# A change to a kernel

A Trainium2 kernel in raw Bass. Each change is traced through the code before it is run; then its result is given, and at the end why.

## The inputs

From the reference program:

~~~python
D_MODEL = 1024
BATCH = 1
SEQ = 256
DEPTH = 2
D_FF = 2816
RWKV_HEADS = 8
RWKV_HEAD_DIM = 64
RWKV_WIDTH = RWKV_HEADS * RWKV_HEAD_DIM
RWKV_DECAY_RANK = 32
RWKV_A_RANK = 32
RWKV_GATE_RANK = 96
MLSTM_HEADS = 4
MLSTM_HEAD_DIM = 128
MLSTM_WIDTH = MLSTM_HEADS * MLSTM_HEAD_DIM
MLSTM_CONV = 4
MLSTM_CHUNK = 128
RWKV_COLS = 3 * RWKV_WIDTH + RWKV_DECAY_RANK + RWKV_A_RANK + RWKV_GATE_RANK
MLSTM_COLS = 4 * MLSTM_WIDTH + 2 * MLSTM_HEADS
GATE_COLS = 2 * D_MODEL
N_IN = RWKV_COLS + MLSTM_COLS + GATE_COLS
RMS_EPS = 1e-6
RWKV_GN_EPS = 64e-5
MLSTM_NORM_EPS = 1e-5
L2_EPS = 1e-12
kernel_name = 'hybrid_rwkv7_mlstm_macaron_adaln'
~~~

The reference program's inputs, by name, type and shape:

~~~text
x: float32 [1, 256, 1024]
c: float32 [1, 1024]
ada_w: float32 [2, 1024, 9216]
ada_b: float32 [2, 9216]
norm_g: float32 [2, 3, 1024]
ffn_w_in: float32 [2, 2, 1024, 5632]
ffn_w_out: float32 [2, 2, 2816, 1024]
mix_w_in: float32 [2, 1024, 5800]
rwkv_mu: float32 [2, 1696]
rwkv_w0: float32 [2, 512]
rwkv_w_up: float32 [2, 32, 512]
rwkv_a0: float32 [2, 512]
rwkv_a_up: float32 [2, 32, 512]
rwkv_g_up: float32 [2, 96, 512]
rwkv_k_k: float32 [2, 512]
rwkv_k_a: float32 [2, 512]
rwkv_r_k: float32 [2, 8, 64]
rwkv_ln_g: float32 [2, 512]
rwkv_ln_b: float32 [2, 512]
mlstm_conv_w: float32 [2, 4, 1024]
mlstm_conv_b: float32 [2, 1024]
mlstm_gate_b: float32 [2, 8]
mlstm_ln_g: float32 [2, 512]
branch_w_rwkv: float32 [2, 512, 1024]
branch_w_mlstm: float32 [2, 512, 1024]
mix_w_out: float32 [2, 1024, 1024]
final_g: float32 [1024]
~~~

## The kernel

This version passes the check below. Parts that the changes do not touch are left out, as marked.

~~~python
from contextlib import ExitStack
import numpy as np
import concourse.bass as bass
from concourse import mybir
F32 = mybir.dt.float32
ALU = mybir.AluOpType
ACT = mybir.ActivationFunctionType
AXX = mybir.AxisListType.X
P = 128
D = 1024
KT = D // P
T = 256
TT = T // P
DEPTH = 2
FF = 2816
NC = FF // P
# ... lines 17 to 47 left out
UNITS = 2
# ... lines 49 to 60 left out
DECAY = float(np.exp(-0.5))
# ... lines 62 to 66 left out
R_ADA, R_NORM, ROWS_A = 0, 72, 96
RB_MU, RB_MUWA, RB_MUG, RB_W0, RB_A0, RB_KK, RB_KA, RB_RK, RB_LNG, RB_LNB = 0, 12, 13, 14, 18, 22, 26, 30, 34, 38
RB_CW, RB_CB, RB_MLG, RB_BI, RB_BF, ROWS_B = 42, 74, 82, 86, 87, 88
N_PARAM_DMAS = 20
class Steps:
    def __init__(self, name, numbers, sem):
        self.name, self.sem = name, sem
        self.known = numbers.get(name)
        self.numbers = numbers
# ... lines 76 to 85 stand in the diff
    def close(self):
        self.numbers[self.name] = self.labels
    def at(self, l, label):
        if self.known is None:
            return self.sem, 1
        return self.sem, self.known[(l, label)]
    def last(self, l=None):
        return self.sem, self.count
def trunk(nc, numbers, x_in, c_in, ada_w, ada_b, norm_g, ffn_w_in, ffn_w_out, mix_w_in, rwkv_mu, rwkv_w0,
          rwkv_w_up, rwkv_a0, rwkv_a_up, rwkv_g_up, rwkv_k_k, rwkv_k_a, rwkv_r_k, rwkv_ln_g, rwkv_ln_b,
          conv_w, conv_b, gate_b, mlstm_ln_g, branch_r, branch_m, w_out, final_g, out):
    with ExitStack() as ctx:
        def sb(name, shape):
            return ctx.enter_context(nc.sbuf_tensor(name, shape, F32))
        def sem(name):
            return ctx.enter_context(nc.semaphore(name))
        def view(flat, *shape):
            names = "abcd"[:len(shape)]
            return flat.rearrange("p (" + " ".join(names) + ") -> p " + " ".join(names),
                                  **dict(zip(names, shape)))
        x = sb("x", [P, KT, T])
        xn = sb("xn", [P, TT, D])
        hT = sb("hT", [P, KT, T])
# ... lines 109 to 113 left out
        mod = sb("mod", [P, 72])
        mod_next = sb("mod_next", [P, 16])
        gate_c = sb("gate_c", [P, KT])
# ... lines 117 to 124 stand in the diff
        rows_b = sb("rows_b", [P, P])
        par_a = sb("par_a", [P, P])
# ... lines 127 to 130 left out
        ident = sb("ident", [P, P])
        ones = sb("ones", [P, T])
# ... lines 133 to 139 left out
        eps = sb("eps", [P, 4])
        raw = sb("raw", [P, 12, T + 1])
# ... lines 142 to 152 left out
        arena = sb("arena", [P, 16128])
# ... lines 154 to 160 left out
        hid = carve(2, T)
        sil = carve(2, T)
# ... lines 163 to 192 left out
        h_s = view(xt_flat[:, 256:640], 6, 64)
        d_in, d_ex, d_neg, d_end = (view(p2_flat, 4, T)[:, n, :] for n in range(4))
# ... lines 195 to 201 stand in the diff
        branch_gates = view(arena[:, 0:1024], 2, 2, T)
        merged = view(xn[:, :, :].rearrange("p a b -> p (a b)"), KT, T)
        yn_r = xn[:, :, 0:512]
        yn_m = xn[:, :, 512:1024]
        ps = ctx.enter_context(nc.psum_tensor("ps", [P, 8, 512], F32))
        def quad(b):
            return view(ps[:, b, :], 4, P)
        def duo(b):
            return view(ps[:, b, :], 2, T)
        slot_full = [sem(f"slot_full{s}") for s in range(SLOTS)]
        slot_free = sem("slot_free")
        ada_full = [sem(f"ada_full{s}") for s in range(2)]
        first_full = [sem(f"first_full{s}") for s in range(6)]
# ... lines 215 to 217 left out
        g_full = sem("g_full")
        params_full = sem("params_full")
        stored = sem("stored")
        gu_ready = sem("gu_ready")
        sil_ready = sem("sil_ready")
        hid_ready = sem("hid_ready")
        PE = Steps("pe_done", numbers, sem("pe_done"))
        DV = Steps("dve_done", numbers, sem("dve_done"))
        AC = Steps("act_done", numbers, sem("act_done"))
        PO = Steps("pool_done", numbers, sem("pool_done"))
        def slot_of(l, use):
            return (l * USES + use) % SLOTS
        def landed(l, use):
            u = l * USES + use
            return slot_full[u % SLOTS], 16 * sum(FILL[n % USES] for n in range(u % SLOTS, u + 1, SLOTS))
        def freed(l, use):
            return slot_free, l * USES + use - SLOTS + 1
# ... lines 235 to 241 stand in the diff
        @block.sync
        def _(sp):
            def chunk(l, half, c):
                use = half * (NC + N_MIX) + c
                slot, col = slot_of(l, use), c * P
                if l or use >= SLOTS:
                    sp.wait_ge(*freed(l, use))
# ... lines 249 to 255 left out
            def ffn(l, half):
                for c in range(NC):
                    chunk(l, half, c)
            sp.dma_start(rows_c[:, :], c_in.rearrange("a (k p) -> (a k) p", p=P)).then_inc(c_full, 16)
            sp.dma_start(xn[:, :, :], x_in.rearrange("b (t p) d -> p (b t) d", p=P)).then_inc(x_full, 16)
            for u in range(2, 8):
                sp.dma_start(ada_first[:, u - 2], ada_rows(0, u // UNITS * BLOCK, u % UNITS))\
                  .then_inc(first_full[u - 2], 16)
            for l in range(DEPTH):
# ... lines 265 to 267 left out
                for b, pieces in enumerate(PROJ):
                    use = NC + b
                    slot, wide = slot_of(l, use), sum(w for _, w in pieces)
                    sp.wait_ge(*freed(l, use))
                    dst = view(ring[:, slot, 0:8 * wide], 8, wide)
# ... lines 273 to 277 left out
                for ct in range(KT):
                    use = NC + N_PROJ + ct
                    slot, cols = slot_of(l, use), slice(ct * P, ct * P + P)
                    sp.wait_ge(*freed(l, use))
# ... lines 282 to 289 left out
                for n in range(N_OUT):
                    use = NC + N_PROJ + N_MERGE + n
                    slot = slot_of(l, use)
                    sp.wait_ge(*freed(l, use))
                    sp.dma_start(view(ring[:, slot, 0:2048], 8, 256),
# ... lines 295 to 306 stand in the diff
        @block.gpsimd
        def _(po):
            def fill(tile, value, label=None):
                if PO.last(None)[1]:
                    po.wait_ge(*PO.last(None))
                po.memset(tile, value).then_inc(*PO.step(label))
            def keep(tile, op, base, pattern, cm, other, label=None):
                po.wait_ge(*PO.last(None))
                po.affine_select(out=tile, in_=tile, compare_op=op, fill=other, base=base,
                                 pattern=pattern, channel_multiplier=cm).then_inc(*PO.step(label))
# ... lines 317 to 357 left out
            for n in (2, 1):
                po.wait_ge(*PO.last(None))
                po.tensor_tensor(mask_n[:, n, :], mask_n[:, n, :], mask_n[:, n - 1, :], ALU.subtract)\
                  .then_inc(*PO.step("constants" if n == 1 else None))
            for l in range(DEPTH):
                for half in range(2):
                    for n, (layer, col) in enumerate(ada_blocks(l, half)):
                        for h in range(UNITS):
                            u = (ADA_BEFORE[l, half] + n) * UNITS + h
                            po.wait_ge(ada_done, 4 * units_summed(u - 2))
                            unit(layer, col, u)
            PO.close()
        @block.scalar
# ... lines 371 to 399 stand in the diff
                ll = slice(l, l + 1)
                params = (
                    (rows_a[R_ADA:R_ADA + 72, :], rows(ada_b[ll, :])),
                    (rows_a[R_NORM:R_NORM + 24, :], norm_g[ll, :, :].rearrange("a n (r p) -> (a n r) p", p=P)),
                    (rows_b[RB_MU:RB_MU + 12, :], rows(rwkv_mu[ll, 0:C_WA])),
                    (rows_b[RB_MUWA:RB_MUWA + 1, 0:64], rwkv_mu[ll, C_WA:C_G]),
                    (rows_b[RB_MUG:RB_MUG + 1, 0:96], rwkv_mu[ll, C_G:C_Q]),
                    (rows_b[RB_W0:RB_W0 + 4, :], rows(rwkv_w0[ll, :])),
                    (rows_b[RB_A0:RB_A0 + 4, :], rows(rwkv_a0[ll, :])),
                    (rows_b[RB_KK:RB_KK + 4, :], rows(rwkv_k_k[ll, :])),
                    (rows_b[RB_KA:RB_KA + 4, :], rows(rwkv_k_a[ll, :])),
                    (rows_b[RB_RK:RB_RK + 4, :], rwkv_r_k[ll, :, :].rearrange("a (r h) n -> (a r) (h n)", h=2)),
                    (rows_b[RB_LNG:RB_LNG + 4, :], rows(rwkv_ln_g[ll, :])),
                    (rows_b[RB_LNB:RB_LNB + 4, :], rows(rwkv_ln_b[ll, :])),
                    (rows_b[RB_CW:RB_CW + 32, :], conv_w[ll, :, :].rearrange("a w (r p) -> (a w r) p", p=P)),
                    (rows_b[RB_CB:RB_CB + 8, :], rows(conv_b[ll, :])),
                    (rows_b[RB_MLG:RB_MLG + 4, :], rows(mlstm_ln_g[ll, :])),
                    (rows_b[RB_BI:RB_BI + 1, 0:4], gate_b[ll, 0:4]),
                    (rows_b[RB_BF:RB_BF + 1, 0:4], gate_b[ll, 4:8]),
                    (up_wa[0:32, 0, :], rwkv_w_up[ll, :, :].rearrange("a r n -> (a r) n")),
                    (up_wa[32:64, 1, :], rwkv_a_up[ll, :, :].rearrange("a r n -> (a r) n")),
                    (up_g[:, :], rwkv_g_up[ll, :, :].rearrange("a r n -> (a r) n")),
                )
# ... lines 423 to 429 stand in the diff
                    act(x[:, 4 * n:4 * n + 4, t * P:t * P + P], quad(2 * t + n), ACT.Copy, f"x {t} {n}")
# ... lines 431 to 444 stand in the diff
                act(raw_wa[:, 1:T + 1], ps[0:64, 6, 0:256], ACT.Copy)
                act(raw_g[:, 1:T + 1], ps[0:96, 6, 256:512], ACT.Copy, "low rank")
# ... lines 447 to 474 left out
                ac.wait_ge(*PE.at(l, "k turned"))
                ac.wait_ge(*DV.at(l, "cols_m"))
                for h in range(NH):
                    act(wk[:, h, :], quad(5)[:, h, :], ACT.Copy, "wk" if h == 3 else None,
                        scale=cols_m[:, 16 + h:17 + h])
# ... lines 480 to 484 left out
                for g in range(2):
                    for q in range(2):
# ... lines 487 to 491 left out
                        act(aa, ps[:, 4, 256:512], ACT.Sigmoid, f"sigmoids {p}",
                            bias=par_b[:, RB_A0 + p:RB_A0 + p + 1])
                        act(sq, raw[:, 4 + p, 1:T + 1], ACT.Square, f"kk squared {p}",
                            scale=par_b[:, RB_KK + p:RB_KK + p + 1])
# ... lines 496 to 501 left out
                        for c in range(4):
                            act(d_end[:, 64 * c:64 * c + 64], cum[:, 64 * c:64 * c + 64], ACT.Exp,
                                scale=DECAY, bias=nle[:, c:c + 1])
                        act(pend[:, q, :], nle[:, :], ACT.Exp, f"decays {p}")
                        ac.wait_ge(*PE.at(l, f"turned {p} 0"))
                        act(v_tm[:, q, :, :], view(ps[:, 0, 0:256], 2, P), ACT.Copy)
                        act(az[:, 4 * q:4 * q + 4, 0:64], view(ps[:, 0, 256:512], 4, 64), ACT.Copy, f"turned {p} 0")
                        ac.wait_ge(*PE.at(l, f"turned {p} 1"))
# ... lines 510 to 513 left out
                    def copy(label, dst, bank):
                        for n in range(2):
                            ac.wait_ge(*PE.at(l, f"{label} {g} {n}"))
# ... lines 517 to 528 left out
                act(stat[:, 1, :], stat[:, 1, :], ACT.Sqrt, "r deviation", scale=1.0 / 64, bias=eps[:, 1:2])
                for ct in range(KT):
                    ac.wait_ge(*PE.at(l, f"gates {ct}"))
# ... lines 532 to 555 stand in the diff
            V = nc.vector
            def link(l, ins, label=None):
                ins.then_inc(*DV.step(label))
                dv.wait_ge(*DV.last(l))
            def free(ins, label=None):
                ins.then_inc(*DV.step(label))
            def ada_unit(u, sums, stage, full):
                dv.wait_ge(*full)
                dst = ada_acc[:, u // UNITS % 2, :]
                for k in range(4):
                    n, kk_ = 4 * sums + k, 4 * (u % UNITS) + k
                    if kk_ == 0:
                        V.tensor_scalar(dst, stage[:, 0, :], cond[:, 0:1], None, ALU.mult).then_inc(ada_done, 1)
                    else:
                        dv.wait_ge(ada_done, n)
                        V.scalar_tensor_tensor(dst, stage[:, k, :], cond[:, kk_:kk_ + 1], dst,
                                               ALU.mult, ALU.add).then_inc(ada_done, 1)
            def ada_block(u, sums, place, label):
                dv.wait_ge(ada_done, 4 * (sums + 1))
                link(None, V.transpose(ada_turn[:, :], ada_acc[:, u // UNITS % 2, :]))
                free(V.tensor_reduce(ada_red[:, place, :], view(ada_turn[:, :], 16, 32), AXX, ALU.add), label)
            def ada_of_chunk(l, half, c):
                for n in units_of_chunk(l, half, c):
                    u = ADA_BEFORE[l, half] * UNITS + n
                    ada_unit(u, units_summed(u) - 1, ada_stage[:, u % 2], unit_landed(u))
                    if n % UNITS:
                        ada_block(u, units_summed(u) - 1, n // UNITS, f"ada {half} {n // UNITS}")
            def factors(l, name, gate, shift, factor, gain_rows):
                if gate is not None:
                    free(V.tensor_scalar(gate_c[:, :], mod[:, gate:gate + 8], factor, factor, ALU.mult, ALU.add),
# ... lines 586 to 606 stand in the diff
                    dv.wait_ge(*PE.at(l, f"Y {name} {b}"))
# ... lines 608 to 616 stand in the diff
                    V.tensor_tensor(hid[:, c % 2, :], sil[:, c % 2, :], ps[:, 4 + c % 2, 256:512], ALU.mult)\
                     .then_inc(hid_ready, 1)
                    ada_of_chunk(l, half, c)
                    if c == NC - 3:
                        dv.wait_ge(*PE.at(l, f"ada {half}"))
                        if half == 0:
                            link(l, V.tensor_tensor(mod[:, 16:40], ps[:, 7, 0:24], par_a[:, R_ADA + 16:R_ADA + 40],
                                                    ALU.add), "ada 0 read")
                            factors(l, "half 0", 16, 24, 0.5, R_NORM + 8)
                        else:
                            last = l + 1 == DEPTH
# ... lines 628 to 637 stand in the diff
                link(l, V.tensor_copy(par_b[:, 0:ROWS_B], ps[:, 7, 256:256 + ROWS_B]), label)
# ... lines 639 to 644 stand in the diff
            def head_norm(l, y4, groups, size, name):
                mean, var = stat[:, 0, 0:groups], stat[:, 1, 0:groups]
# ... lines 647 to 658 left out
                dv.wait_ge(*AC.at(l, name + " deviation"))
                link(l, V.reciprocal(var, var))
# ... lines 661 to 667 stand in the diff
                    ada_block(u, sums, u // UNITS, f"ada {u // UNITS}")
# ... lines 669 to 695 stand in the diff
                dv.wait_ge(*AC.at(l, "low rank"))
                shift(raw_wa[:, 1:T + 1], raw_wa[:, 0:T], par_b[0:64, RB_MUWA:RB_MUWA + 1], low_wa[:, :], None,
# ... lines 698 to 740 left out
                scale = float(P) ** -0.5
# ... lines 742 to 767 left out
                for g in range(2):
# ... lines 769 to 811 left out
                    def evac(label, n, dst, bank):
                        dv.wait_ge(*PE.at(l, f"{label} {g} {n}"))
                        free(V.tensor_copy(dst, quad(3 * n + bank)), f"{label} {g} {n}")
                    def grow(label, n):
                        dv.wait_ge(*PE.at(l, f"{label} {g} {n}"))
# ... lines 817 to 854 left out
                for p in range(4):
                    scratch = y_tmp[:, p % 2, :]
                    dv.wait_ge(*PE.at(l, f"y turned {p // 2}"))
# ... lines 858 to 863 left out
                for ct in range(KT):
# ... lines 865 to 867 left out
                    link(l, V.tensor_tensor(sg, sg, duo(6 + ct % 2), ALU.mult), f"merged {ct}")
# ... lines 869 to 890 stand in the diff
            def mm(out_, lhsT, rhs, start=True, stop=True, **kw):
                return nc.tensor.matmul(out_, lhsT, rhs, start=start, stop=stop, **kw)
# ... lines 893 to 906 stand in the diff
                red = ada_red[:, first:first + blocks, :].rearrange("p a (b c) -> p (a b) c", c=4)
                for b in range(4):
                    last = mm(ps[32 * b:32 * b + 32, bank, at:at + 4 * blocks], spread[:, :], red[:, :, b])
                last.then_inc(*PE.step(label))
            def params(label):
                turn(ps[:, 7, 128:128 + ROWS_A], rows_a[0:ROWS_A, :])
                turn(ps[:, 7, 256:256 + ROWS_B], rows_b[0:ROWS_B, :]).then_inc(*PE.step(label))
            def ffn(l, half, name, before):
                use0 = half * (NC + N_MIX)
                n0 = (2 * l + half) * NC
                def up(c):
                    w = view(ring[:, slot_of(l, use0 + c), 0:2048], 8, 2, P)
# ... lines 919 to 927 stand in the diff
                    last.then_inc(gu_ready, 1)
                def down(c):
                    w = view(ring[:, slot_of(l, use0 + c), 2048:3072], 8, P)
                    pe.wait_ge(hid_ready, n0 + c + 1)
                    for k in range(KT):
                        last = mm(duo(k // 2)[:, k % 2, :], w[:, k, :], hid[:, c % 2, :],
                                  start=(c == 0 and k % 2 == 0), stop=(c == NC - 1), skip_group_check=True)
                        if c == NC - 1 and k % 2:
                            last.then_inc(*PE.step(f"Y {name} {k // 2}"))
                    if c < NC - 1:
                        last.then_inc(slot_free, 1)
                up(0)
                up(1)
                down(0)
                for c in range(1, NC):
                    if c == NC - 3:
                        last_block = len(ada_blocks(l, half)) - 1 if half else 5
                        pe.wait_ge(*DV.at(l, f"ada {half} {last_block}"))
                        ada_columns(7, 0, 0, last_block + 1, f"ada {half}")
                    if c == NC - 2 and half and l + 1 < DEPTH:
# ... lines 948 to 953 stand in the diff
            pe.wait_ge(c_full, 16)
            pe.wait_ge(*PO.at(None, "ident"))
            turn(ps[:, 4, 0:8], rows_c[:, :]).then_inc(*PE.step("c columns"))
            pe.wait_ge(x_full, 16)
            pe.wait_ge(*PO.at(None, "spread"))
            for t in range(TT):
                for k in range(KT):
# ... lines 961 to 987 stand in the diff
                    use = NC + b
# ... lines 989 to 991 left out
                def product(out_, w, cols, tokens=None, after=False):
                    for k in range(KT):
                        if after:
                            hT_ready(l, "half 0", k)
                        if tokens is None:
                            last = mm(out_, w[:, k, cols], hT[:, k, :], start=(k == 0), stop=(k == KT - 1))
                        else:
                            last = mm(out_, hT[:, k, tokens], w[:, k, cols], start=(k == 0), stop=(k == KT - 1))
                        if k == 0 and owed[0]:
# ... lines 1001 to 1020 stand in the diff
                for i in range(8):
# ... lines 1022 to 1028 stand in the diff
                    if i % 2:
                        last.then_inc(*PE.step(f"qk {i // 2}"))
                for half in range(2):
                    for t in range(TT):
                        if half == 0:
                            pe.wait_ge(*AC.at(l, f"proj {4 + t}"))
# ... lines 1035 to 1060 left out
                for h in range(NH):
                    last = mm(duo(2 + h // 2)[:, h % 2, :], head_rows(h), R[:, nm, :])
                    if h == 0:
                        last.then_inc(slot_free, 1)
# ... lines 1065 to 1077 left out
                last.then_inc(*PE.step("k turned"))
# ... lines 1079 to 1091 left out
                for i in range(8):
                    c, h = divmod(i, NH)
                    dst = ps[:, i // 2, (i % 2) * 256:(i % 2) * 256 + 129]
# ... lines 1095 to 1111 left out
                for g in range(2):
# ... lines 1113 to 1203 left out
                    for i, q, t, hh in instances:
                        for c, cc in chunks(i, t, 0, 3):
                            at = 64 * (q + 2 * (c // 2))
                            dst = ps[hh, 4 + c % 2, at:at + 64]
# ... lines 1208 to 1243 left out
                pe.wait_ge(*DV.at(l, "r normed"))
                for b in range(2):
# ... lines 1246 to 1248 left out
                    last.then_inc(*PE.step(f"y turned {b}"))
# ... lines 1250 to 1270 left out
                for d in range(KT):
# ... lines 1272 to 1275 left out
                    for k in range(KT):
# ... lines 1277 to 1280 left out
                        if k == 0 and owed[0]:
                            last.then_inc(slot_free, 1)
                            owed[0] = False
# ... lines 1284 to 1301 stand in the diff
        "rwkv_ln_b", "mlstm_conv_w", "mlstm_conv_b", "mlstm_gate_b", "mlstm_ln_g", "branch_w_rwkv",
        "branch_w_mlstm", "mix_w_out", "final_g"]
# ... lines 1304 to 1316 left out
~~~

## The check

Each version is built for the chip and then run in the instruction-level simulator with its race detector on. The run must end, and the outputs must be finite and agree with the reference within bounds. A version can fail by a data race, a semaphore race, a deadlock, NaN or inf, wrong values, a read of memory that it has not written, or a refusal by the build. The simulator fills memory that was never written with NaN and refuses most reads of bytes that still belong to an earlier tile.

## Change 1, to the kernel above

~~~diff
--- before.py
+++ after.py
@@ -76,10 +76,10 @@
         self.count = 0
         self.layer = None
         self.labels = {}
-    def step(self, label=None):
+    def step(self, label=None, layer=None):
         self.count += 1
         if label is not None:
-            key = (self.layer, label)
+            key = (self.layer if layer is None else layer, label)
             assert key not in self.labels, key
             self.labels[key] = self.count
         return self.sem, 1
@@ -117,8 +117,9 @@
         shift_c = sb("shift_c", [P, KT])
         scale_c = sb("scale_c", [P, KT])
         cond = sb("cond", [P, KT])
+        final_c = sb("final_c", [P, KT])
+        ahead_c = sb("ahead_c", [P, 2])
         rs = sb("rs", [P, T])
-        ss = sb("ss", [P, 2 * TT])
         rstd = sb("rstd", [P, TT])
         rows_c = sb("rows_c", [8, P])
         rows_a = sb("rows_a", [P, P])
@@ -195,7 +196,8 @@
         sw, aa, cum, cum_x = (view(p2t_flat, 4, T)[:, n, :] for n in range(4))
         kk, sq, bb_, kp = (view(xt_flat, 4, T)[:, n, :] for n in range(4))
         ada_first = view(arena[:, 2048:2048 + 6 * 4 * BLOCK], 6, 4, BLOCK)
-        final_row = arena[:, 4096:4096 + D]
+        final_diag = view(arena[:, 4096:4096 + D], KT, P)
+        scaled = view(arena[:, 13312:13312 + KT * (T + 1)], KT, T + 1)
         shift_tmp = view(xn[:, 0, 0:512], 2, T)
         y_tmp = view(arena[:, 1024:1536], 2, T)
         head_sq = arena[:, 12288:13312]
@@ -235,7 +237,7 @@
         def ada_rows(l, col, n):
             return ada_w[l, n * 512:n * 512 + 512, col:col + BLOCK].rearrange("(k p) n -> p k n", p=P)
         def units_summed(u):
-            return u + 1 - 4 if u >= 8 else 2
+            return u - 1 if u >= 8 else 2
         def unit_landed(u):
             return ada_full[u % 2], 16 * (u // 2 + 1 - 3 if u >= 8 else 1)
         block = ctx.enter_context(nc.Block())
@@ -295,12 +297,9 @@
                                  w_out[ll, :, n * 256:n * 256 + 256].rearrange("a (k p) n -> p (a k) n", p=P))\
                       .then_inc(slot_full[slot], 16)
                 ffn(l, 1)
-            sp.wait_ge(*DV.at(DEPTH - 1, "x mixer 3"))
-            sp.dma_start(final_row, final_g.rearrange("(a n) -> a n", a=1).broadcast_to([P, D]))\
-              .then_inc(g_full, 16)
             for t in range(TT):
                 for n in range(2):
-                    sp.wait_ge(*DV.at("end", f"out {t} {n}"))
+                    sp.wait_ge(*(AC if n else DV).at("end", f"out {t} {n}"))
                     sp.dma_start(out[0, t * P:t * P + P, n * 512:n * 512 + 512], xn[:, t, n * 512:n * 512 + 512])\
                       .then_inc(stored, 16)
             sp.wait_ge(stored, TT * 2 * 16)
@@ -371,29 +370,39 @@
         def _(ac):
             def act(out_, in_, func, label=None, **kw):
                 nc.scalar.activation(out_, in_, func, **kw).then_inc(*AC.step(label))
-            def squares(l, name):
-                for b in range(4):
-                    ac.wait_ge(*DV.at(l, f"x {name} {b}"))
+            def scaled_ahead(l, name):
+                for k in range(KT):
+                    if k % 2 == 0:
+                        ac.wait_ge(*DV.at(l, f"x {name} {k // 2}"))
+                    act(scaled[:, k, 0:T], x[:, k, :], ACT.Identity, f"scaled {name} {k}", scale=scale_c[:, k:k + 1])
+                for b in (2, 3):
                     act(hT[:, 2 * b:2 * b + 2, :], x[:, 2 * b:2 * b + 2, :], ACT.Square, f"squares {name} {b}")
+                nc.scalar.preload_act_table_set("natural_log_exp_and_others")
             def modulated(l, name):
                 ac.wait_ge(*PE.at(l, f"sum {name}"))
                 act(rs[:, :], ps[:, 6, 0:T], ACT.Ln, scale=1.0 / D, bias=eps[:, 0:1])
                 ac.wait_ge(*AC.last())
                 act(rs[:, :], rs[:, :], ACT.Exp, f"rs {name}", scale=-0.5)
                 for k in (0, 1, 2, 4, 6):
-                    ac.wait_ge(*DV.at(l, f"scaled {name} {k // 2}"))
+                    ac.wait_ge(*DV.at(l, f"normed {name} {max(k, k // 2 * 2 + (k > 1))}"))
                     act(hT[:, k, :], hT[:, k, :], ACT.Identity, f"hT {name} {k}",
                         scale=scale_c[:, k:k + 1], bias=shift_c[:, k:k + 1])
-            def ffn(l, half):
+            def ffn(l, half, before):
+                nc.scalar.preload_act_table(ACT.Silu)
                 for c in range(NC):
                     n = (2 * l + half) * NC + c
+                    if c == 0 and before[1] != "start":
+                        ac.wait_ge(*DV.at(l, f"ahead {before[1]}"))
+                        nc.scalar.activation(sil[:, 0, :], sil[:, 0, :], ACT.Silu, bias=ahead_c[:, 0:1])\
+                          .then_inc(sil_ready, 1)
+                        continue
                     ac.wait_ge(gu_ready, n + 1)
                     if n >= 2:
                         ac.wait_ge(hid_ready, n - 1)
                     nc.scalar.activation(sil[:, c % 2, :], ps[:, 4 + c % 2, 0:256], ACT.Silu).then_inc(sil_ready, 1)
             ac.wait_ge(*PE.at(None, "c columns"))
             act(cond[:, :], ps[:, 4, 0:8], ACT.Silu, "cond")
-            ac.wait_ge(*PO.at(None, "rows_b"))
+            nc.scalar.preload_act_table_set("natural_log_exp_and_others")
             def params_of(l):
                 def rows(src):
                     return src.rearrange("a (r p) -> (a r) p", p=P)
@@ -423,7 +432,6 @@
                 assert len(params) == N_PARAM_DMAS
                 for dst, src in params:
                     ac.dma_start(dst, src).then_inc(params_full, 16)
-            params_of(0)
             for t in range(TT):
                 for n in range(2):
                     ac.wait_ge(*PE.at(None, f"x turned {t} {n}"))
@@ -431,14 +439,16 @@
             ac.wait_ge(*AC.last())
             for b in range(4):
                 act(hT[:, 2 * b:2 * b + 2, :], x[:, 2 * b:2 * b + 2, :], ACT.Square, f"squares start {b}")
+            ac.wait_ge(*PO.at(None, "rows_b"))
+            params_of(0)
             modulated(None, "start")
             for l in range(DEPTH):
                 AC.layer = l
-                ffn(l, 0)
+                ffn(l, 0, (l - 1, "half 1") if l else (None, "start"))
                 ac.wait_ge(*PO.at(None, "constants"))
-                squares(l, "half 0")
+                scaled_ahead(l, "half 0")
                 modulated(l, "half 0")
-                for b in range(6):
+                for b in range(1, 6):
                     ac.wait_ge(*PE.at(l, f"proj {b}"))
                     act(raw[:, 2 * b:2 * b + 2, 1:T + 1], duo(b), ACT.Copy, f"proj {b}")
                 ac.wait_ge(*PE.at(l, "low rank"))
@@ -532,24 +542,29 @@
                     if ct >= 2:
                         ac.wait_ge(*DV.at(l, f"merge {ct - 2}"))
                     act(branch_gates[:, ct % 2], duo(4 + ct % 2), ACT.Sigmoid, f"gates {ct}")
-                squares(l, "mixer")
+                scaled_ahead(l, "mixer")
                 modulated(l, "mixer")
                 if l + 1 < DEPTH:
                     ac.wait_ge(*PE.at(l - 1 if l else None, "params next"))
                     ac.wait_ge(*PE.at(l, "g 1"))
                     params_of(l + 1)
-                ffn(l, 1)
+                else:
+                    ac.dma_start(rows_c[:, :], final_g.rearrange("(k p) -> k p", p=P)).then_inc(g_full, 16)
+                ffn(l, 1, (l, "mixer"))
                 if l + 1 < DEPTH:
-                    squares(l, "half 1")
+                    scaled_ahead(l, "half 1")
                     modulated(l, "half 1")
             AC.layer = "end"
+            nc.scalar.preload_act_table(ACT.Sqrt)
+            for b in range(4):
+                ac.wait_ge(*DV.at(DEPTH - 1, f"x half 1 {b}"))
+                act(hT[:, 2 * b:2 * b + 2, :], x[:, 2 * b:2 * b + 2, :], ACT.Square, f"squares {b}")
+            ac.wait_ge(*PE.at("end", "sum"))
+            act(rstd[:, :], ps[:, 0, 0:TT], ACT.Sqrt, "root", scale=1.0 / D, bias=eps[:, 0:1])
+            ac.wait_ge(*DV.at("end", "rstd"))
             for t in range(TT):
-                for n in range(2):
-                    ac.wait_ge(*PE.at("end", f"x turned {t} {n}"))
-                    act(arena[:, 5120 + 512 * (2 * t + n):5632 + 512 * (2 * t + n)], ps[:, 4 + 2 * t + n, :], ACT.Square, f"squares {t} {n}",
-                        accum_out=ss[:, 2 * t + n:2 * t + n + 1])
-            ac.wait_ge(*DV.at("end", "summed"))
-            act(rstd[:, :], rstd[:, :], ACT.Sqrt, "root", scale=1.0 / D, bias=eps[:, 0:1])
+                ac.wait_ge(*PE.at("end", f"x turned {t} 1"))
+                act(xn[:, t, 512:1024], ps[:, 5 + 2 * t, :], ACT.Identity, f"out {t} 1", scale=rstd[:, t:t + 1])
             AC.close()
         @block.vector
         def _(dv):
@@ -586,21 +601,35 @@
                          f"gate {name}")
                 if shift is not None:
                     free(V.tensor_copy(shift_c[:, :], mod[:, shift:shift + 8]))
+                    free(V.tensor_copy(scaled[:, :, T], mod[:, shift:shift + 8]))
                     free(V.scalar_tensor_tensor(scale_c[:, :], mod[:, shift + 8:shift + 16], 1.0,
                                                 par_a[:, gain_rows:gain_rows + 8], ALU.add, ALU.mult),
                          f"factors {name}")
             def modulated(l, name):
                 dv.wait_ge(*AC.at(l, f"rs {name}"))
-                for b in range(4):
-                    two = slice(2 * b, 2 * b + 2)
+                for k in range(2):
+                    free(V.tensor_tensor(hT[:, k, :], x[:, k, :], rs[:, :], ALU.mult), f"normed {name} {k}")
+                for b in range(1, 4):
+                    two, k = slice(2 * b, 2 * b + 2), 2 * b + 1
                     free(V.tensor_tensor(hT[:, two, :], x[:, two, :],
                                          rs[:, :].unsqueeze(1).broadcast_to([P, 2, T]), ALU.mult),
-                         f"scaled {name} {b}")
-                    if b:
-                        k = 2 * b + 1
-                        dv.wait_ge(*DV.last())
-                        free(V.tensor_scalar(hT[:, k, :], hT[:, k, :], scale_c[:, k:k + 1], shift_c[:, k:k + 1],
-                                             ALU.mult, ALU.add), f"hT {name} {k}")
+                         f"normed {name} {k}")
+                    dv.wait_ge(*DV.last())
+                    free(V.tensor_scalar(hT[:, k, :], hT[:, k, :], scale_c[:, k:k + 1], shift_c[:, k:k + 1],
+                                         ALU.mult, ALU.add), f"hT {name} {k}")
+            def squares(l, name):
+                for b in range(2):
+                    two = slice(2 * b, 2 * b + 2)
+                    free(V.tensor_tensor(hT[:, two, :], x[:, two, :], x[:, two, :], ALU.mult))
+                dv.wait_ge(*DV.last())
+                for b in range(1, 4):
+                    if b > 1:
+                        dv.wait_ge(*AC.at(l, f"squares {name} {b}"))
+                    link(l, V.tensor_tensor(hT[:, 0:2, :], hT[:, 0:2, :], hT[:, 2 * b:2 * b + 2, :], ALU.add),
+                         f"squares {name}" if b == 3 else None)
+            def ahead(l, name, n, bank, dst, label=None):
+                free(V.tensor_copy(ahead_c[:, n:n + 1], ps[:, bank, T:T + 1]))
+                free(V.tensor_tensor(dst, ps[:, bank, 0:T], rs[:, :], ALU.mult), label)
             def residual(l, name):
                 dv.wait_ge(*DV.at(l, f"gate {name}"))
                 for b in range(4):
@@ -608,9 +637,19 @@
                     for k in (2 * b, 2 * b + 1):
                         free(V.scalar_tensor_tensor(x[:, k, :], duo(b)[:, k % 2, :], gate_c[:, k:k + 1], x[:, k, :],
                                                     ALU.mult, ALU.add), f"x {name} {b}" if k % 2 else None)
-            def ffn(l, half):
+            def ffn(l, half, before):
                 for c in range(NC):
                     n = (2 * l + half) * NC + c
+                    if c == 0 and before[1] != "start":
+                        dv.wait_ge(gu_ready, n + 1)
+                        ahead(*before, 0, 4, sil[:, 0, :], f"ahead {before[1]}")
+                        ahead(*before, 1, 7, hid[:, 0, :])
+                        dv.wait_ge(*DV.last())
+                        dv.wait_ge(sil_ready, n + 1)
+                        V.scalar_tensor_tensor(hid[:, 0, :], hid[:, 0, :], ahead_c[:, 1:2], sil[:, 0, :],
+                                               ALU.add, ALU.mult).then_inc(hid_ready, 1)
+                        ada_of_chunk(l, half, c)
+                        continue
                     dv.wait_ge(sil_ready, n + 1)
                     if c >= 2:
                         dv.wait_ge(slot_free, l * USES + half * (NC + N_MIX) + c - 1)
@@ -628,10 +667,20 @@
                             link(l, V.tensor_tensor(mod[:, 64:72], ps[:, 7, 0:8], par_a[:, R_ADA + 64:R_ADA + 72],
                                                     ALU.add), "ada 1 read" if last else None)
                             factors(l, "half 1", 64, None, 0.5, None)
+                            if last:
+                                dv.wait_ge(*PE.at(l, "final column"))
+                                link(l, V.tensor_copy(final_c[:, :], ps[:, 7, 128:136]))
+                                free(V.tensor_tensor(final_diag, ident[:, :].unsqueeze(1).broadcast_to([P, KT, P]),
+                                                     final_c[:, :].unsqueeze(2).broadcast_to([P, KT, P]),
+                                                     ALU.mult), "final diagonals")
                             if not last:
                                 free(V.tensor_copy(mod_next[:, :], ps[:, 7, 8:24]), "ada 1 read")
                                 params(l, "params next")
                                 first_factors(l, mod_next[:, :], "half 1")
+                    if half == 0 and c == NC - 1:
+                        dv.wait_ge(*PE.at(l, "ada 2"))
+                        link(l, V.tensor_tensor(mod[:, 40:64], ps[:, 7, 0:24], par_a[:, R_ADA + 40:R_ADA + 64],
+                                                ALU.add), "ada 2 read")
             def params(l, label):
                 dv.wait_ge(*PE.at(l, label))
                 free(V.tensor_copy(par_a[:, 0:ROWS_A], ps[:, 7, 128:128 + ROWS_A]))
@@ -639,6 +688,7 @@
                 free(V.tensor_scalar(one_m_ka[:, :], par_b[:, RB_KA:RB_KA + 4], -1.0, 1.0, ALU.mult, ALU.add))
             def first_factors(l, sums, name):
                 free(V.tensor_tensor(shift_c[:, :], sums[:, 0:8], par_a[:, R_ADA:R_ADA + 8], ALU.add))
+                free(V.tensor_tensor(scaled[:, :, T], sums[:, 0:8], par_a[:, R_ADA:R_ADA + 8], ALU.add))
                 link(l, V.tensor_tensor(scale_c[:, :], sums[:, 8:16], par_a[:, R_ADA + 8:R_ADA + 16], ALU.add))
                 link(l, V.scalar_tensor_tensor(scale_c[:, :], scale_c[:, :], 1.0, par_a[:, R_NORM:R_NORM + 8],
                                                ALU.add, ALU.mult), f"factors {name}")
@@ -661,7 +711,8 @@
                 link(l, V.tensor_tensor(y4, y4, per_head(var), ALU.mult), name + " normed")
             dv.wait_ge(*AC.at(None, "cond"))
             for u, stage, full in ((0, ada_stage[:, 0], ada_full[0]), (1, ada_stage[:, 1], ada_full[1]),
-                                   (4, ada_first[:, 2], first_full[2]), (5, ada_first[:, 3], first_full[3])):
+                                   (4, ada_first[:, 2], first_full[2]), (5, ada_first[:, 3], first_full[3]),
+                                   (6, ada_first[:, 4], first_full[4]), (7, ada_first[:, 5], first_full[5])):
                 sums = u if u < 2 else u - 2
                 ada_unit(u, sums, stage, (full, 16))
                 if u % UNITS:
@@ -669,27 +720,34 @@
             link(None, V.memset(stat[:, :, :], 0.0))
             params(None, "params next")
             dv.wait_ge(*PE.at(None, "ada"))
-            for n in range(4):
-                free(V.tensor_copy(mod_next[:, 4 * n:4 * n + 4], ps[:, 5 - n % 2, 4 * (n // 2):4 * (n // 2) + 4]))
+            free(V.tensor_copy(mod_next[:, 0:4], ps[:, 5, 0:4]))
+            free(V.tensor_copy(mod_next[:, 4:8], ps[:, 4, 16:20]))
+            free(V.tensor_copy(mod_next[:, 8:16], ps[:, 5, 8:16]))
             dv.wait_ge(*DV.last())
             first_factors(None, mod_next[:, :], "start")
             modulated(None, "start")
             for l in range(DEPTH):
                 DV.layer = l
-                ffn(l, 0)
+                ffn(l, 0, (l - 1, "half 1") if l else (None, "start"))
                 residual(l, "half 0")
+                squares(l, "half 0")
                 modulated(l, "half 0")
                 dv.wait_ge(*PO.at(None, "constants"))
-                dv.wait_ge(*PE.at(l, "ada 2"))
-                link(l, V.tensor_tensor(mod[:, 40:64], ps[:, 7, 256:280], par_a[:, R_ADA + 40:R_ADA + 64],
-                                        ALU.add), "ada 2 read")
+                dv.wait_ge(*PE.at(l, "proj 0"))
+                for i, bank in ((0, 4), (1, 7)):
+                    ahead(l, "half 0", i, bank, raw[:, i, 1:T + 1])
+                dv.wait_ge(*DV.last())
+                for i in range(2):
+                    free(V.tensor_scalar(raw[:, i, 1:T + 1], raw[:, i, 1:T + 1], ahead_c[:, i:i + 1], None, ALU.add),
+                         f"proj 0" if i else None)
+                dv.wait_ge(*DV.last())
                 free(V.memset(v_aug[:, :, :, 128:129], 1.0))
                 link(l, V.memset(conv_in[:, :, 0:3], 0.0))
                 def shift(cur, prev, mu, dst, label, scratch):
                     link(l, V.tensor_tensor(scratch, prev, cur, ALU.subtract))
                     link(l, V.scalar_tensor_tensor(dst, scratch, mu, cur, ALU.mult, ALU.add), label)
                 for i in range(12):
-                    if i % 2 == 0:
+                    if i > 1 and i % 2 == 0:
                         dv.wait_ge(*AC.at(l, f"proj {i // 2}"))
                     shift(raw[:, i, 1:T + 1], raw[:, i, 0:T], par_b[:, RB_MU + i:RB_MU + i + 1],
                           raw[:, i, 1:T + 1], f"shifted {i}", shift_tmp[:, i % 2, :])
@@ -869,22 +927,20 @@
                     link(l, V.tensor_tensor(merged[:, ct, :], sg[:, 0, :], sg[:, 1, :], ALU.add), f"merge {ct}")
                 factors(l, "mixer", 40, 48, 1.0, R_NORM + 16)
                 residual(l, "mixer")
+                squares(l, "mixer")
                 modulated(l, "mixer")
-                ffn(l, 1)
+                ffn(l, 1, (l, "mixer"))
                 residual(l, "half 1")
                 if l + 1 < DEPTH:
+                    squares(l, "half 1")
                     modulated(l, "half 1")
             DV.layer = "end"
-            dv.wait_ge(*AC.at("end", f"squares {TT - 1} 1"))
-            free(V.tensor_tensor(rstd[:, :], ss[:, 0::2], ss[:, 1::2], ALU.add), "summed")
             dv.wait_ge(*AC.at("end", "root"))
-            link("end", V.reciprocal(rstd[:, :], rstd[:, :]))
-            dv.wait_ge(g_full, 16)
+            link("end", V.reciprocal(rstd[:, :], rstd[:, :]), "rstd")
             for t in range(TT):
-                for n in range(2):
-                    cols = slice(n * 512, n * 512 + 512)
-                    free(V.scalar_tensor_tensor(xn[:, t, cols], ps[:, 4 + 2 * t + n, :], rstd[:, t:t + 1],
-                                                final_row[:, cols], ALU.mult, ALU.mult), f"out {t} {n}")
+                dv.wait_ge(*PE.at("end", f"x turned {t} 0"))
+                free(V.tensor_scalar(xn[:, t, 0:512], ps[:, 4 + 2 * t, :], rstd[:, t:t + 1], None, ALU.mult),
+                     f"out {t} 0")
             DV.close()
         @block.tensor
         def _(pe):
@@ -893,14 +949,28 @@
             def turn(out_, in_):
                 n = in_.shape[0]
                 return nc.tensor.transpose(out_, in_, ident[0:n, 0:n])
-            def sum_squares(l, name, owed=False):
+            def first_squares():
                 for k in range(KT):
                     if k % 2 == 0:
-                        pe.wait_ge(*AC.at(l, f"squares {name} {k // 2}"))
+                        pe.wait_ge(*AC.at(None, f"squares start {k // 2}"))
                     last = mm(ps[:, 6, 0:T], ones[:, 0:P], hT[:, k, :], start=(k == 0), stop=(k == KT - 1))
-                    if k == 0 and owed:
-                        last.then_inc(slot_free, 1)
-                last.then_inc(*PE.step(f"sum {name}"))
+                last.then_inc(*PE.step("sum start"))
+            def ahead(l, name, w0, w1):
+                pe.wait_ge(*DV.at(l, f"factors {name}"))
+                for n, w in enumerate((w0, w1)):
+                    for k in range(KT):
+                        if n == 0:
+                            pe.wait_ge(*AC.at(l, f"scaled {name} {k}"))
+                        if n and k == KT // 2:
+                            pe.wait_ge(*DV.at(l, f"squares {name}"))
+                            for j in range(2):
+                                last = mm(ps[:, 6, 0:T], ones[:, 0:P], hT[:, j, :], start=(j == 0), stop=(j == 1))
+                            last.then_inc(*PE.step(f"sum {name}", l))
+                        last = mm(ps[:, (4, 7)[n], 0:T + 1], w(k), scaled[:, k, :], start=(k == 0),
+                                  stop=(k == KT - 1))
+                        if n == k == 0:
+                            last.then_inc(slot_free, 1)
+                return last
             def hT_ready(l, name, k):
                 pe.wait_ge(*(AC if k in (0, 1, 2, 4, 6) else DV).at(l, f"hT {name} {k}"))
             def ada_columns(bank, at, first, blocks, label):
@@ -919,9 +989,12 @@
                     pe.wait_ge(*landed(l, use0 + c))
                     if n0 + c >= 2:
                         pe.wait_ge(hid_ready, n0 + c - 1)
+                    if c == 0 and before[1] != "start":
+                        ahead(*before, lambda k: w[:, k, 0, :], lambda k: w[:, k, 1, :]).then_inc(gu_ready, 1)
+                        return
                     for g in range(2):
                         for k in range(KT):
-                            if c == 0 and g == 0:
+                            if c == (before[1] != "start") and g == 0:
                                 hT_ready(*before, k)
                             last = mm(duo(4 + c % 2)[:, g, :], w[:, k, g, :], hT[:, k, :], start=(k == 0),
                                       stop=(k == KT - 1))
@@ -948,6 +1021,14 @@
                         pe.wait_ge(params_full, 16 * N_PARAM_DMAS * (l + 2))
                         pe.wait_ge(*DV.at(l, "ada 1 read"))
                         params("params next")
+                    if c == NC - 2 and half and l + 1 == DEPTH:
+                        pe.wait_ge(g_full, 16)
+                        pe.wait_ge(*DV.at(l, "ada 1 read"))
+                        turn(ps[:, 7, 128:136], rows_c[:, :]).then_inc(*PE.step("final column"))
+                    if c == NC - 1 and half == 0:
+                        pe.wait_ge(*DV.at(l, "ada 0 11"))
+                        pe.wait_ge(*DV.at(l, "ada 0 read"))
+                        ada_columns(7, 0, 6, 6, "ada 2")
                     if c + 1 < NC:
                         up(c + 1)
                     down(c)
@@ -961,27 +1042,24 @@
                     last = turn(quad(2 * t + k // 4)[:, k % 4, :], xn[:, t, k * P:k * P + P])
                     if k % 4 == 3:
                         last.then_inc(*PE.step(f"x turned {t} {k // 4}"))
+            first_squares()
             pe.wait_ge(*AC.at(None, "cond"))
-            for n in range(2):
-                for h in range(2):
-                    pe.wait_ge(first_full[4 * n + h], 16)
-                for i in range(4):
-                    for k in range(KT):
-                        stage = ada_first[:, 4 * n + k // 4, k % 4, :]
-                        last = mm(ps[:, 4, 4 * n + i:4 * n + i + 1], stage[:, i * P:i * P + P], cond[:, k:k + 1],
-                                  start=(n == i == k == 0), stop=(k == KT - 1), skip_group_check=True)
-                if n == 0:
-                    pe.wait_ge(params_full, 16 * N_PARAM_DMAS)
-                    params("params next")
-                    pe.wait_ge(*AC.at(None, "x 1 1"))
-                    sum_squares(None, "start")
-            pe.wait_ge(*DV.at(None, "ada 2"))
-            for n in range(2):
-                ada_columns(5, 4 * n, 2 * n, 1, f"ada {n}" if n == 0 else "ada")
+            for h in range(2):
+                pe.wait_ge(first_full[h], 16)
+            for i in range(4):
+                for k in range(KT):
+                    stage = ada_first[:, k // 4, k % 4, :]
+                    last = mm(ps[:, 4, 16 + i:17 + i], stage[:, i * P:i * P + P], cond[:, k:k + 1],
+                              start=(i == k == 0), stop=(k == KT - 1), skip_group_check=True)
+            pe.wait_ge(params_full, 16 * N_PARAM_DMAS)
+            params("params next")
+            pe.wait_ge(*DV.at(None, "ada 0"))
+            ada_columns(5, 0, 0, 1, "ada 0")
+            pe.wait_ge(*DV.at(None, "ada 3"))
+            ada_columns(5, 8, 2, 2, "ada")
             for l in range(DEPTH):
                 PE.layer = l
                 ffn(l, 0, "half 0", (l - 1, "half 1") if l else (None, "start"))
-                sum_squares(l, "half 0", True)
                 pe.wait_ge(*PO.at(None, "constants"))
                 owed = [False]
                 def block_of(b):
@@ -1001,20 +1079,22 @@
                             last.then_inc(slot_free, 1)
                             owed[0] = False
                     return last
-                pe.wait_ge(*DV.at(l, "ada 0 11"))
-                ada_columns(7, 256, 6, 6, "ada 2")
+                pe.wait_ge(*DV.at(l, "ada 2 read"))
                 for b in range(4):
                     w = block_of(b)
-                    for n in range(3):
+                    if b == 0:
+                        ahead(l, "half 0", lambda k: w[:, k, 0:P], lambda k: w[:, k, P:2 * P])\
+                            .then_inc(*PE.step("proj 0"))
+                    for n in range(2 * (b == 0), 3):
                         i = 3 * b + n
-                        last = product(duo(i // 2)[:, i % 2, :], w, slice(n * P, n * P + P), after=i == 0)
+                        last = product(duo(i // 2)[:, i % 2, :], w, slice(n * P, n * P + P), after=i == 2)
                         if i % 2:
                             last.then_inc(*PE.step(f"proj {i // 2}"))
                     owed[0] = True
-                pe.wait_ge(*DV.at(l, "ada 2 read"))
                 w = block_of(4)
                 product(ps[0:64, 6, 0:256], w, slice(0, 64))
                 product(ps[0:96, 6, 256:512], w, slice(64, 160)).then_inc(*PE.step("low rank"))
+                pe.wait_ge(*DV.at(l, "proj 0"))
                 product(ps[0:4, 7, 0:256], w, slice(160, 164))
                 product(ps[0:4, 7, 256:512], w, slice(164, 168)).then_inc(*PE.step("i f"))
                 at = 168
@@ -1022,7 +1102,7 @@
                     if i in (1, 4, 7):
                         owed[0] = True
                         w, at = block_of({1: 5, 4: 6, 7: 7}[i]), 0
-                    if i % 2 == 0:
+                    if i % 2 == 0 and i:
                         pe.wait_ge(*AC.at(l, f"proj {i // 2}"))
                     last = product(duo(i // 2)[:, i % 2, :], w, slice(at, at + P))
                     at += P
@@ -1284,18 +1364,22 @@
                     if d % 2:
                         last.then_inc(*PE.step(f"Y mixer {d // 2}"))
                         owed[0] = True
-                sum_squares(l, "mixer", True)
                 ffn(l, 1, "half 1", (l, "mixer"))
-                if l + 1 < DEPTH:
-                    sum_squares(l, "half 1", True)
             PE.layer = "end"
+            pe.wait_ge(*DV.at(DEPTH - 1, "final diagonals"))
             for b in range(4):
                 pe.wait_ge(*DV.at(DEPTH - 1, f"x half 1 {b}"))
                 for k in (2 * b, 2 * b + 1):
                     for t in range(TT):
-                        last = turn(quad(4 + 2 * t + k // 4)[:, k % 4, :], x[:, k, t * P:t * P + P])
+                        last = mm(quad(4 + 2 * t + k // 4)[:, k % 4, :], x[:, k, t * P:t * P + P], final_diag[:, k, :])
                         if k % 4 == 3:
                             last.then_inc(*PE.step(f"x turned {t} {k // 4}"))
+                pe.wait_ge(*AC.at("end", f"squares {b}"))
+                for k in (2 * b, 2 * b + 1):
+                    for t in range(TT):
+                        last = mm(ps[:, 0, t:t + 1], hT[:, k, t * P:t * P + P], ones[:, 0:1],
+                                  start=(k == t == 0), stop=(k == KT - 1), skip_group_check=True)
+            last.then_inc(*PE.step("sum"))
             PE.close()
 _INS = ["x", "c", "ada_w", "ada_b", "norm_g", "ffn_w_in", "ffn_w_out", "mix_w_in", "rwkv_mu", "rwkv_w0",
         "rwkv_w_up", "rwkv_a0", "rwkv_a_up", "rwkv_g_up", "rwkv_k_k", "rwkv_k_a", "rwkv_r_k", "rwkv_ln_g",
~~~

### Trace

1. The diff in order.
- `Steps.step` takes a layer override.
- New `final_c` and `ahead_c`; `ss` removed. `final_row` becomes `final_diag` (arena 4096:5120). New `scaled`, arena 13312:15368.
- `units_summed` becomes `u - 1`.
- SP drops the `final_g` load, and output waits split between AC and DV.
- ACT: `squares` becomes `scaled_ahead`, `ffn` gains a c == 0 path, `params_of(0)` moves later, and the end uses squares of x in `hT`.
- DV: new `squares` and `ahead`, a c == 0 path, "ada 2 read" moves into the ffn, units 6 and 7 are summed, and `raw` tiles 0 and 1 come from banks 4 and 7.
- PE: `sum_squares` becomes `first_squares` plus `ahead` (banks 4, 7, 6), "ada 2" moves into the ffn, projection block 0 is split, and the end uses `final_diag` products.

2. `Steps` override. PE calls `PE.step(f"sum {name}", l)` while `PE.layer` may already be l+1. For the second layer, before = (0, "half 1") gives key (0, "sum half 1"), and ACT waits `PE.at(0, "sum half 1")`. The keys match.

3. Ada counts. DV sums units 0, 1, 4, 5, 6, 7, with sums 0, 1, 2, 3, 4, 5. Unit 8 then has sums `units_summed(8) - 1` = 6, and unit 10 has 8. For Pool at u = 8, `units_summed(6)` = 2, so units 0 and 1 have left the staging slots; at u = 10 it is 7, which includes unit 8. Units 2 and 3 go through PE: `ada_first[:, 0]` and `[:, 1]`, columns 16:20 of bank 4, start only at i = k = 0. By the Trainium skill's PSUM page that clears the bank's bits, so columns 17 to 19 overwrite first and then add. `mod_next` pieces 0:4, 4:8 and 8:16 match blocks 0, 1 and 2 to 3. The counts agree.

4. Does `scaled` overlay live bytes at the start? Six stages of 4 × 512 (16 groups of 32 per block) put `ada_first[:, 5]` at 12288:14336, which covers part of `scaled`. `first_factors(None, ...)` writes `scaled[:, :, T]` only after PE "ada", which waits DV "ada 3", after unit 7 was read. Other carved tiles lie in left-out lines.

5. Who writes `scaled` before PE reads it? Columns 0:T come from ACT `scaled {name} {k}`, waited per k. Column T comes from DV before the "factors" label, waited at the top of `ahead`. Both are covered.

6. Deadlock question at the end of an ffn. PE at c = NC-1 = 21 waits "ada 0 11". DV chunk 21 needs `gu_ready` from up(21), issued by PE in trip 20, and runs `ada_of_chunk` before waiting for "ada 2". No cycle appears. For the final column, DV in chunk 19 waits on PE's turn. PE in trip 20 reaches it after "ada 1 read" and down(19), whose `hid_ready` DV has already raised; `g_full` comes from ACT's DMA, issued before its ffn. That also advances.

7. The c == 0 path. PE writes bank 4 (257 columns), bank 7 (257 columns) and bank 6, then raises `gu_ready`. DV copies the bias columns, scales by `rs`, ACT applies Silu in place, and DV waits `sil_ready` before forming `hid`. up(2) returns to bank 4 after `hid_ready` n0 + 1, which follows DV's reads. The value is w·(x·scale)·rs + w·shift, as intended.

8. DV `residual` followed by `squares`. Residual ends with `free(V.scalar_tensor_tensor(x[:, k, :], ...))`, which only increments. `squares` then starts `V.tensor_tensor(hT[:, two, :], x[:, two, :], x[:, two, :], ...)`. Is there a wait on DV's own count between them? The waits in residual are on the gate and on PE "Y". None covers the x writes, and `dv.wait_ge(*DV.last())` comes only after both squares. The Trainium skill's Vector page says same-engine order alone does not make a read after write safe, though it also measures one intervening op as sufficient. Here six residual ops lie between x[1] and its reader, and four between x[3] and its reader. On the chip this may be harmless. For a detector that wants a semaphore it is an unordered pair; elsewhere the kernel waits even across several ops, as with `DV.at(l, f"gate {name}")` after `factors`. The suspicion stays open.

9. Mixer projections and PSUM. In block 0, `ahead(l, "half 0", ...)` writes tiles 0 and 1 to `ps[:, (4, 7)[n], 0:T + 1]` and raises "proj 0". DV's reads of banks 4 and 7 come in `ahead(l, "half 0", i, bank, raw[:, i, 1:T + 1])`, after its `modulated`, after `PO.at(None, "constants")` and after PE "proj 0".
PE then runs i = 2 into `duo(1)[0]` with `after=True`, i = 3 into `duo(1)[1]`, and so on. In block b = 2 with n = 2, i = 8 goes to `duo(4)[:, 0]`, bank 4, columns 0:256. Those are the columns DV reads for tile 0.

10. What orders that write after the read? The i = 2 product waits `hT_ready` for k = 0 to 7. The DV ones are "hT half 0 3", 5 and 7, all inside `modulated` and therefore before DV's `ahead`. The ACT ones precede ACT's projection copies. `product` for i = 3 to 8 has `after=False` and no wait. `pe.wait_ge(*DV.at(l, "proj 0"))` stands after `block_of(4)` and the low-rank products, just before `product(ps[0:4, 7, 0:256], ...)`. It guards bank 7 only, because i = 8 to 11 are already issued. Lines 989 to 991 in `block_of` are left out; nothing printed there names DV. Slot landings depend on SP, which waits on `slot_free` raised by PE itself at these points. Before the change, bank 4 in this loop held no unread product, so no wait was needed.

11. Size of that window. Between "proj 0" and i = 8 PE has six products of eight matmuls, which may outlast DV's four short ops on one schedule, but no semaphore says so. The Trainium skill's PSUM page says a TensorE write and a VectorE read in one bank and quadrant at once raise a collision. The write-after-read on bank 4 is therefore unordered in both layers.

12. Remaining places. `qk` i = 0 writes bank 0 without an AC wait; tile 0 no longer sits there, and residual's bank 0 read precedes `hT`. At the end, bank 0 sums start after "x half 1 0", and the single start clears column 1's bit too. The squares and `rstd` chain has its waits. `final_diag` is labelled and waited.

13. Forecast: counts, keys and values hold, and no deadlock shows. The unordered bank 4 pair, DV `ahead` against PE i = 8, is present on every schedule as a missing order. DV reading x just after writing it may be flagged even earlier. Both fall in the same class, a data race.

Verdict before the run: it fails with a data race (chance of passing: 10 in 100).

### Result

The version failed with a data race.

~~~text
RaceCondition: Single-core race (core 0)
READ(x) without proper synchronization with prior op WRITE(x) which is DVE instruction #198, but this READ is only synchronized with DVE instructions through #197.
Prior Instruction I-2204 : DVE TensorScalarPtr wait:S[pe_done]>=12 out=[dt.float32@x_set:[[2048, 128], [1, 256]]] in=[dt.float32@ps_set:[[4096, 128], [1, 256]], dt.float32@gate_c_set:[[8, 128], [1, 1]], dt.float32@x_set:[[2048, 128], [1, 256]]] op0=AluOpType.mult reverse0=False op1=AluOpType.add reverse1=False apply_transpose=False is_tensor_scalar_addr=False is_scalar_tensor_tensor=True is_tensor_tensor_scan=False negate_second_output=False  update:S[dve_done]++1
Current Instruction I-2215 : DVE TensorTensor out=[dt.float32@hT_set:[[2048, 128], [1, 512]]] in=[dt.float32@x_set:[[2048, 128], [1, 512]], dt.float32@x_set:[[2048, 128], [1, 512]]] op=AluOpType.mult  update:S[dve_done]++1
~~~

## Trying a fix

Step 8 found it: instruction #198 is `residual`'s write of `x`, while I-2215, the first product in `squares`, is synchronized only through #197. `squares` must wait for each "x" label. Steps 9 to 11's bank 4 overwrite also needs a wait, before `i == 8`.

~~~diff
--- before.py
+++ after.py
@@ -621,4 +621,5 @@
                 for b in range(2):
                     two = slice(2 * b, 2 * b + 2)
+                    dv.wait_ge(*DV.at(l, f"x {name} {b}"))
                     free(V.tensor_tensor(hT[:, two, :], x[:, two, :], x[:, two, :], ALU.mult))
                 dv.wait_ge(*DV.last())
@@ -1088,4 +1089,6 @@
                     for n in range(2 * (b == 0), 3):
                         i = 3 * b + n
+                        if i == 8:
+                            pe.wait_ge(*DV.at(l, "proj 0"))
                         last = product(duo(i // 2)[:, i % 2, :], w, slice(n * P, n * P + P), after=i == 2)
                         if i % 2:
~~~

Each "x" label sits on the odd tile's write, so its count covers both tiles that the square reads. DV's "proj 0" follows its reads of banks 4 and 7 and needs only PE's earlier "proj 0" and Pool's "constants", so neither wait closes a cycle. No count changes. The remaining risk is an arena overlay of `scaled` or `final_diag` in left-out lines, which the first fault may have hidden. Chance of passing: 75 in 100.

The patched version passed the check.

The run confirms that both waits fit without deadlock and that the `x` race is gone; it was not run on a chip. The need for the bank 4 wait, tested by no run alone, is not proven by it. That wait orders more than bank 4 needs: i = 8 also waits for DV's adds in `raw`. "needs only" is false: DV also passes `dv.wait_ge(*AC.at(l, f"rs {name}"))`, itself behind earlier PE sums. The arena risk was a guess at left-out lines.

## Why change 1 failed

The rule, from the message: a DVE read needs a wait or an explicit drain that covers an earlier DVE write of the bytes it reads. In the passing kernel the squares ran on ACT behind `ac.wait_ge(*DV.at(l, f"x {name} {b}"))`. The Vector page that step 8 cites measured one intervening DVE op as enough to remove stale reads, and seven stand between this write and its reader, so by that measurement a stale read is not to be expected here, and the `x` waits may do no more on a chip than satisfy the checker. The same page adds that AWS's compiler still treats a same-engine read after write as needing a semaphore.

The trace in hindsight. The forecast of a data race was right. Step 8 reached the lines that failed but left the suspicion open, and step 13 ranked the bank 4 pair first, noting only that the `x` read "may be flagged even earlier"; the message confirms that. The result settles step 8's doubt: the checker demands the wait even across several DVE ops. The bank 4 pair of steps 9 to 11 was never reported by a run. The patched version orders it with a wait before i = 8 and keeps the later wait after the low-rank products, which then holds nothing more back. Step 4 rested partly on left-out carve lines, and step 10 on left-out lines of `block_of`.

To carry over. When work moves from one engine to another, list the waits that stood at its old place; a read now on the same engine as its writer still needs a wait that covers the write, on that engine's own count or on a count that follows it, or an explicit drain.
